# A change to a kernel

A Trainium2 kernel in Tile. Each change is traced through the code before it is run; then its result is given, and at the end why.

## The inputs

From the reference program:

~~~python
D_MODEL = 1024
BATCH = 1
SEQ = 512
DEPTH = 2
GRID_W = 64
CTX_LEN = 256
N_MIXERS = 4
QBLOCK = 128
ROPE_BASE = 10000.0
LN_EPS = 1e-5
RMS_EPS = 1e-6
NEG_INF = -1e30
DEEPNORM_ALPHA = (2.0 * DEPTH) ** 0.25
DEEPNORM_BETA = (8.0 * DEPTH) ** -0.25
MLA_HEADS = 16
MLA_NOPE_DIM = 64
MLA_ROPE_DIM = 32
MLA_V_DIM = 64
MLA_Q_LORA = 384
MLA_KV_LORA = 256
NA_HEADS = 16
NA_HEAD_DIM = 64
NA_ROWS = 8
NA_COLS = 16
NA_QCOLS = 16
NA_KCOLS = 32
DIFF_HEADS = 8
DIFF_HEAD_DIM = 64
SWA_HEADS = 16
SWA_KV_HEADS = 4
SWA_HEAD_DIM = 64
SWA_WINDOW = 128
FFN_HIDDEN = 2816
FFN_CONV = 3
kernel_name = 'hybrid_diffusion_prefix_trunk'
~~~

The reference program's inputs, by name, type and shape:

~~~text
x: float32 [1, 512, 1024]
c: float32 [1, 1024]
ctx: float32 [1, 256, 1024]
c_ctx: float32 [1024]
ada_w: float32 [2, 1024, 6144]
ada_b: float32 [2, 6144]
ln1_g: float32 [2, 1024]
ln1_b: float32 [2, 1024]
ln2_g: float32 [2, 1024]
ln2_b: float32 [2, 1024]
ffn_w_in: float32 [2, 1024, 5632]
ffn_conv_w: float32 [2, 3, 5632]
ffn_conv_b: float32 [2, 5632]
ffn_w_out: float32 [2, 2816, 1024]
mla_w_in: float32 [1, 1024, 672]
mla_q_norm: float32 [1, 384]
mla_kv_norm: float32 [1, 256]
mla_w_qb: float32 [1, 384, 1536]
mla_w_kvb: float32 [1, 256, 2048]
mla_w_o: float32 [1, 1024, 1024]
na_w_qkv: float32 [1, 1024, 3072]
na_rpb: float32 [1, 16, 15, 31]
na_w_o: float32 [1, 1024, 1024]
diff_w_qkv: float32 [0, 1024, 3072]
diff_lambda: float32 [0, 4, 64]
diff_subln: float32 [0, 128]
diff_w_o: float32 [0, 1024, 1024]
swa_w_qkv: float32 [0, 1024, 1536]
swa_sinks: float32 [0, 16]
swa_w_o: float32 [0, 1024, 1024]
~~~

## The kernel

This version passes the check below.

~~~python
from contextlib import ExitStack
import concourse.bass as bass
import concourse.tile as tile
from concourse import mybir
from concourse.masks import make_identity
from concourse._compat import with_exitstack
F32 = mybir.dt.float32
F32R = mybir.dt.float32r
AF = mybir.ActivationFunctionType
ALU = mybir.AluOpType
AX = mybir.AxisListType
PSUM = bass.MemoryType.PSUM
DRAM = bass.MemoryType.DRAM
D = 1024
S = 512
C = 256
T = S + C
NH = 16
KD = D // 128
FC = 22
ALPHA = 4.0 ** 0.25
LN_EPS = 1e-5
RMS_EPS = 1e-6
MLA_SCALE = 96.0 ** -0.5
NA_SCALE = 64.0 ** -0.5
GEOM = (0, 1, 1, 2)
BAND = (0, 64, 192, 256)
NVK = ((0, 1), (6, 7), (7, 8), (2, 3))
RPB = 15 * 31
PAD = 32
def f(ap):
    return ap.bitcast(F32)
def chunks(ap, k):
    return ap.rearrange("p (k n) -> p k n", k=k)
@with_exitstack
def trunk(ctx, tc, x, cx, cc, ada_w, ada_b, vec, ln1_g, ln1_b, ln2_g, ln2_b, w_in, w_out, m_in, m_qb,
          m_kvb, m_o, n_qkv, n_rpb, n_o, cs, kcs, msk, out, tap=None):
    nc = tc.nc
    tap = tap or (lambda *a: None)
    def pool(name, bufs=1, side=None, space=None):
        kw = {}
        if side:
            kw["side"] = side
        if space is not None:
            kw["space"] = space
        es = ExitStack()
        p = es.enter_context(tc.tile_pool(name=name, bufs=bufs, **kw))
        return p, es.close
    const, _c0 = pool("const")
    ctx.callback(_c0)
    dram, _c1 = pool("scr", space=DRAM)
    ctx.callback(_c1)
    small, _c2 = pool("small", bufs=4)
    ctx.callback(_c2)
    rawp, _c3 = pool("rawp")
    ctx.callback(_c3)
    vt = const.tile([128, vec.shape[1]], F32, name="vt")
    cct = const.tile([128, KD, 2], F32, name="cct")
    nc.sync.dma_start(cct, cc)
    nc.sync.dma_start(vt, vec)
    ident = const.tile([128, 128], F32, name="ident")
    make_identity(nc, ident)
    sil = const.tile([128, KD, 32], F32, name="sil")
    nc.vector.memset(sil, 0.0)
    nc.scalar.activation(sil[:, :, 0:2], cct, AF.Silu)
    mhalf = const.tile([128, 1], F32, name="mhalf")
    nc.vector.memset(mhalf, -0.5)
    fmp = const.tile([128, 2, 3, 2, 16], F32, name="fmp")
    comb = const.tile([128, 3, 2, 2, 8], F32, name="comb")
    QN, KN, LNV, CW, CB = 0, 3, 5, 5 + 64, 5 + 64 + 264
    def lnv(layer, which):
        return vt[:, LNV + (layer * 4 + which) * 8:LNV + (layer * 4 + which) * 8 + 8]
    gates = dram.tile([2, 2, 2, D], F32, name="gates")
    resid = dram.tile([3, T, D], F32, name="resid")
    rp = dram.tile([NH * RPB + 2 * PAD], F32, name="rp")
    zrow = const.tile([1, PAD], F32, name="zrow")
    nc.vector.memset(zrow, 0.0)
    def load(src, n=2048):
        raw = rawp.tile([128, 2048], F32, name="raw", tag="raw", bufs=2)
        last_load[0] = nc.sync.dma_start(raw[:, :n], src).ins
        return raw
    last_load = [None]
    def unit(src, n=2048, p=None, tag="w", bufs=3, eng="p", size=None):
        raw = load(src, n)
        p = p or stream
        hi = p.tile([128, size or 2048], F32R, name=tag + "h", tag=tag + "h", bufs=bufs)
        lo = p.tile([128, size or 2048], F32R, name=tag + "l", tag=tag + "l", bufs=bufs)
        for a in range(0, n, 1024):
            b = min(a + 1024, n)
            nc.scalar.copy(hi[:, a:b], raw[:, a:b])
        for i, a in enumerate(range(0, n, 512)):
            b = min(a + 512, n)
            e = nc.gpsimd if eng == "p" or (eng == "m" and i % 3 == 0) else nc.vector
            e.tensor_tensor(lo[:, a:b], raw[:, a:b], f(hi[:, a:b]), op=ALU.subtract)
        return hi, lo
    def mm3(ps, ah, al, bh, bl, start, stop):
        nc.tensor.matmul(ps, ah, bh, start=start, stop=False)
        nc.tensor.matmul(ps, ah, bl, start=False, stop=False)
        nc.tensor.matmul(ps, al, bh, start=False, stop=stop)
    ada_sb = {}
    def ada_begin(layer, g):
        sb = adap.tile([128, 512], F32, name="adasb", tag="adasb", bufs=1)
        src = bass.AP(tensor=ada_b.tensor, offset=ada_b.offset + (layer * 3 + g) * 2048,
                      ap=[[512, 4], [0, 32], [1, 512]])
        nc.sync.dma_start(sb, src)
        ada_sb[layer, g] = sb
    def ada_rows(layer, g, k0, k1, psp):
        sb = ada_sb[layer, g]
        ps = psp.tile([128, 512], F32, name="adaps", tag="pj", bufs=1)
        for k in range(k0, k1):
            raw = load(ada_w[layer, g, k])
            for j in range(4):
                nc.tensor.matmul(ps[32 * j:32 * j + 32, :], sil[:, k, :], raw[:, 512 * j:512 * j + 512],
                                 start=(k == k0), stop=(k == k1 - 1), tile_position=(0, 32 * j),
                                 skip_group_check=True)
        nc.vector.tensor_tensor(sb, ps, sb, op=ALU.add)
    def ada_end(layer, g, psp):
        sb = ada_sb[layer, g]
        tr = psp.tile([128, 4, 128], F32, name="adatr", tag="pj", bufs=1)
        for i in range(4):
            nc.tensor.transpose(tr[:, i, :], sb[:, 128 * i:128 * i + 128], ident)
        for s in range(2):
            nc.vector.tensor_copy(fmp[:, layer, g, s, :].rearrange("p (j i) -> p j i", j=4),
                                  tr.rearrange("p i (j r) -> p j i r", r=32)[:, :, :, s])
        for s in range(2):
            for j in range(2):
                p = 32 * (j if g == 1 else j + 2) + s
                if g:
                    nc.sync.dma_start(gates[layer, g - 1, s:s + 1, 512 * j:512 * j + 512], sb[p:p + 1, :])
    def ada_pieces():
        for layer, g in ((0, 1), (0, 2), (1, 0), (1, 1), (1, 2)):
            for k in range(0, KD, 2):
                def piece(layer=layer, g=g, k=k):
                    if k == 0:
                        ada_begin(layer, g)
                    ada_rows(layer, g, k, k + 2, ps1)
                    if k == KD - 2:
                        ada_end(layer, g, ps1)
                yield piece
    def combine(slot, layer, which, sc, sh):
        for s in range(2):
            a1 = small.tile([128, 8], F32, name="a1", tag="a1")
            nc.vector.tensor_scalar(a1, sc[:, s], 1.0, None, op0=ALU.add)
            nc.vector.tensor_tensor(comb[:, slot, s, 0], lnv(layer, which), a1, op=ALU.mult)
            nc.vector.tensor_tensor(a1, lnv(layer, which + 1), a1, op=ALU.mult)
            nc.vector.tensor_tensor(comb[:, slot, s, 1], a1, sh[:, s], op=ALU.add)
    def bcast(p, src, tag):
        t = p.tile([128, D], F32, name="bc_" + tag, tag=tag, bufs=1)
        nc.sync.dma_start(t, src.to_broadcast([128, D]))
        return t
    opool, close_o = pool("o0", side="left")
    o = opool.tile([128, 8, T], F32, name="o")
    cpool, close_c = pool("c0", side="right")
    cqh = cpool.tile([128, 3, T], F32R, name="cqh")
    cql = cpool.tile([128, 3, T], F32R, name="cql")
    ckh = cpool.tile([128, 2, T], F32R, name="ckh")
    ckl = cpool.tile([128, 2, T], F32R, name="ckl")
    kph = cpool.tile([128, T], F32R, name="kph")
    kpl = cpool.tile([128, T], F32R, name="kpl")
    adap, close_ada = pool("adap", side="right")
    p0, close_p0 = pool("p0", side="left")
    psA, close_psA = pool("psA", space=PSUM)
    ah = p0.tile([128, KD, T], F32R, name="ah")
    al = p0.tile([128, KD, T], F32R, name="al")
    ada_begin(0, 0)
    ada_rows(0, 0, 0, KD, psA)
    ada_end(0, 0, psA)
    kct = p0.tile([128, 4, 2, 16], F32, name="kct")
    nc.sync.dma_start(kct, kcs)
    xT = o
    win = []
    def load_x(t):
        xt = p0.tile([128, D], F32, name="xt", tag="xt", bufs=2)
        nc.sync.dma_start(xt, x[t * 128:t * 128 + 128] if t < 4 else cx[(t - 4) * 128:(t - 4) * 128 + 128])
        for hf in range(2):
            tr = psA.tile([128, 4, 128], F32, name="xtr", tag="tr", bufs=2)
            for i in range(4):
                k = hf * 4 + i
                nc.tensor.transpose(tr[:, i, :], xt[:, k * 128:k * 128 + 128], ident)
            nc.scalar.copy(xT[:, hf * 4:hf * 4 + 4, t * 128:t * 128 + 128], tr)
    load_x(0)
    for c0, c1 in ((0, 3), (3, 6), (6, 8)):
        n = (c1 - c0) * 672
        win.append(unit(m_in[:, c0 * 672:c1 * 672], n, p=p0, tag="wi", eng="m"))
    with tc.issue_after(last_load[0]):
        for t in range(1, 6):
            load_x(t)
    sc1 = p0.tile([128, 2, 8], F32, name="sc1")
    nc.vector.tensor_scalar(sc1, fmp[:, 0, 0, :, 8:16], 1.0, None, op0=ALU.add)
    sh1 = fmp[:, 0, 0, :, 0:8]
    for t in range(6):
        s = int(t >= 4)
        tl = slice(t * 128, t * 128 + 128)
        for k in range(KD):
            nc.vector.tensor_scalar(xT[:, k, tl], xT[:, k, tl], sc1[:, s, k:k + 1], sh1[:, s, k:k + 1],
                                    op0=ALU.mult, op1=ALU.add)
        nc.scalar.copy(ah[:, :, tl], xT[:, :, tl])
        nc.gpsimd.tensor_tensor(al[:, :, tl], xT[:, :, tl], f(ah[:, :, tl]), op=ALU.subtract)
        pq = psA.tile([128, 384], F32, name="pq", tag="pq", bufs=2)
        pk = psA.tile([128, 288], F32, name="pk", tag="pk", bufs=2)
        for k in range(KD):
            wh, wl = win[k // 3]
            base = (k % 3) * 672
            st, sp = k == 0, k == KD - 1
            mm3(pq, ah[:, k, tl], al[:, k, tl], wh[:, base:base + 384], wl[:, base:base + 384], st, sp)
            mm3(pk, ah[:, k, tl], al[:, k, tl], wh[:, base + 384:base + 672], wl[:, base + 384:base + 672],
                st, sp)
        junk = p0.tile([128, 384], F32, name="junk", tag="junk", bufs=2)
        ss = small.tile([128, 2], F32, name="ss", tag="ss")
        nc.scalar.activation(junk, pq, AF.Square, accum_out=ss[:, 0:1])
        nc.scalar.activation(junk[:, :256], pk[:, :256], AF.Square, accum_out=ss[:, 1:2])
        nc.gpsimd.tensor_scalar(ss[:, 0:1], ss[:, 0:1], 1.0 / 384, RMS_EPS, op0=ALU.mult, op1=ALU.add)
        nc.gpsimd.tensor_scalar(ss[:, 1:2], ss[:, 1:2], 1.0 / 256, RMS_EPS, op0=ALU.mult, op1=ALU.add)
        nc.gpsimd.tensor_tensor(ss, ss, mhalf.to_broadcast([128, 2]), op=ALU.pow)
        nt = p0.tile([128, 5, 128], F32, name="nt", tag="nt", bufs=2)
        nc.scalar.activation(nt[:, 0:3], pq, AF.Copy, scale=ss[:, 0:1])
        nc.scalar.activation(nt[:, 3:5], pk[:, :256], AF.Copy, scale=ss[:, 1:2])
        ke = p0.tile([128, 4, 32], F32, name="ke", tag="ke", bufs=2)
        if t < 4:
            x1, x2 = pk[:, 256:272], pk[:, 272:288]
            co, si = kct[:, t, 0], kct[:, t, 1]
            kw = p0.tile([128, 4, 16], F32, name="kw", tag="kw", bufs=2)
            nc.vector.tensor_tensor(kw[:, 0], x1, co, op=ALU.mult)
            nc.vector.tensor_tensor(kw[:, 1], x2, si, op=ALU.mult)
            nc.vector.tensor_tensor(kw[:, 2], x2, co, op=ALU.mult)
            nc.vector.tensor_tensor(kw[:, 3], x1, si, op=ALU.mult)
            for i in range(4):
                nc.gpsimd.tensor_tensor(ke[:, i, 0:16], kw[:, 0], kw[:, 1], op=ALU.subtract)
                nc.gpsimd.tensor_tensor(ke[:, i, 16:32], kw[:, 2], kw[:, 3], op=ALU.add)
        else:
            nc.gpsimd.memset(ke, 0.0)
            nc.vector.tensor_copy(ke[:, 0], pk[:, 256:288])
            nc.vector.tensor_copy(ke[:, 2], pk[:, 256:288])
        t1 = psA.tile([128, 4, 128], F32, name="t1", tag="tr", bufs=2)
        t2 = psA.tile([128, 4, 128], F32, name="t2", tag="tr", bufs=2)
        for i in range(5):
            nc.tensor.transpose((t1 if i < 3 else t2)[:, i % 3, :], nt[:, i], ident)
        nc.tensor.transpose(t2[:, 2, :], ke.rearrange("p a b -> p (a b)"), ident)
        for i in range(5):
            ps = (t1 if i < 3 else t2)[:, i % 3, :]
            g = vt[:, (QN + i if i < 3 else KN + i - 3):(QN + i if i < 3 else KN + i - 3) + 1]
            dh, dl = (cqh[:, i, tl], cql[:, i, tl]) if i < 3 else (ckh[:, i - 3, tl], ckl[:, i - 3, tl])
            nc.scalar.activation(dh, ps, AF.Copy, scale=g)
            nc.vector.scalar_tensor_tensor(dl, ps, g, f(dh), op0=ALU.mult, op1=ALU.subtract)
        nc.scalar.copy(kph[:, tl], t2[:, 2, :])
        nc.vector.tensor_tensor(kpl[:, tl], t2[:, 2, :], f(kph[:, tl]), op=ALU.subtract)
    tap("cqh", cqh)
    tap("ckh", ckh)
    close_p0()
    close_psA()
    p1, close_p1 = pool("p1", side="left")
    ps1, close_ps1 = pool("ps1", space=PSUM)
    cst = p1.tile([128, 2, S], F32, name="cst")
    nc.sync.dma_start(cst, cs)
    kt = [[[p1.tile([128, T], F32R, name=f"k{par}{b}{n}") for n in "hl"] for par in range(2)] for b in range(2)]
    for b in range(2):
        for par, rows in ((0, slice(64, 128)), (1, slice(0, 64))):
            nc.gpsimd.tensor_copy(kt[b][par][0][rows], f(kph[rows]))
            nc.vector.tensor_copy(kt[b][par][1][rows], f(kpl[rows]))
    vts, qs, es, pts, wkv, wqb, raws = {}, {}, {}, {}, {}, {}, {}
    def w_load(g, which):
        src = m_kvb if which == "k" else m_qb
        for part in range(2 if which == "k" else 3):
            raw = p1.tile([128, 512], F32, name="wr", tag="wr", bufs=3)
            nc.sync.dma_start(raw, src[g, :, part * 512:part * 512 + 512])
            raws[g, which, part] = raw
    def w_split(g, which, part, eng=None):
        n = 1024 if which == "k" else 1536
        if part == 0:
            d = wkv if which == "k" else wqb
            d[g] = [p1.tile([128, n], F32R, name="w" + which + i, tag="w" + which + i, bufs=1) for i in "hl"]
        hi, lo = (wkv if which == "k" else wqb)[g]
        sl = slice(part * 512, part * 512 + 512)
        raw = raws[g, which, part]
        nc.scalar.copy(hi[:, sl], raw)
        (eng or nc.gpsimd).tensor_tensor(lo[:, sl], raw, f(hi[:, sl]), op=ALU.subtract)
    def v_tile(g, t, tag="pj"):
        kvh, kvl = wkv[g]
        tl = slice(t * 128, t * 128 + 128)
        ps = ps1.tile([128, 4, 64], F32, name="vps", tag=tag, bufs=2 if tag == "tr" else 1)
        for c in range(2):
            b = c * 512 + 256
            mm3(ps, ckh[:, c, tl], ckl[:, c, tl], kvh[:, b:b + 256], kvl[:, b:b + 256], c == 0, c == 1)
        v = p1.tile([128, 4, 128], F32R, name="v", tag="v", bufs=9)
        nc.scalar.copy(v[:, :, 0:64], ps)
        nc.vector.tensor_tensor(v[:, :, 64:128], ps, f(v[:, :, 0:64]), op=ALU.subtract)
        vts[g, t] = v
    def k_part(hp, part, tag="pj"):
        a, n = ((0, 512), (512, 256))[part]
        kvh, kvl = wkv[hp // 2]
        ps = ps1.tile([128, 512], F32, name="kps", tag=tag, bufs=2 if tag == "tr" else 1)
        for c in range(2):
            b = c * 512 + (hp % 2) * 128
            mm3(ps[:, :n], kvh[:, b:b + 128], kvl[:, b:b + 128], ckh[:, c, a:a + n], ckl[:, c, a:a + n],
                c == 0, c == 1)
        sides = ((0, slice(0, 64)), (1, slice(64, 128)))
        for par, rows in sides:
            nc.scalar.copy(kt[hp % 2][par][0][rows, a:a + n], ps[rows, :n])
        for par, rows in sides:
            kh, kl = kt[hp % 2][par]
            nc.vector.tensor_tensor(kl[rows, a:a + n], ps[rows, :n], f(kh[rows, a:a + n]), op=ALU.subtract)
    def q_part(h, part, tag="pj"):
        a, n = ((0, 512), (512, 256))[part]
        qwh, qwl = wqb[h // 4]
        if part == 0:
            qs[h] = [p1.tile([128, m], F32R, name=nm, tag=nm, bufs=2)
                     for nm, m in (("rh", S), ("rl", S), ("qh", T), ("ql", T))]
        rh, rl, qh, ql = qs[h]
        ps = ps1.tile([128, 512], F32, name="qps", tag=tag, bufs=2 if tag == "tr" else 1)
        for c in range(3):
            b = (c * 4 + h % 4) * 128
            mm3(ps[:, :n], qwh[:, b:b + 128], qwl[:, b:b + 128], cqh[:, c, a:a + n], cql[:, c, a:a + n],
                c == 0, c == 2)
        nc.scalar.activation(qh[:, a:a + n], ps[:, :n], AF.Copy, scale=MLA_SCALE)
        if part == 0:
            rt = p1.tile([128, S], F32, name="rt", tag="rt", bufs=1)
            nc.vector.tensor_tensor(rt, ps, cst[:, h % 2], op=ALU.mult)
            nc.scalar.copy(rh, rt)
            nc.gpsimd.tensor_tensor(rl, rt, f(rh), op=ALU.subtract)
        nc.vector.scalar_tensor_tensor(ql[:, a:a + n], ps[:, :n], MLA_SCALE, f(qh[:, a:a + n]), op0=ALU.mult,
                                       op1=ALU.subtract)
    def score(h, qg, i):
        rh, rl, qh, ql = qs[h]
        kh, kl = kt[h // 2 % 2][h % 2]
        n = T if qg < 2 else C
        tl = slice(qg * 256 + i * 128, qg * 256 + i * 128 + 128)
        ps = ps1.tile([128, 1024], F32, name="sc", tag="sc", bufs=2)
        if qg < 2:
            mm3(ps[:, 0:512], rh[:, tl], rl[:, tl], kh[:, 0:512], kl[:, 0:512], True, True)
        mm3(ps[:, n - 256:n], qh[:, tl], ql[:, tl], kh[:, 512:768], kl[:, 512:768], True, True)
        st = small.tile([128, 4], F32, name="st", tag="st", bufs=8)
        nc.vector.tensor_reduce(st[:, 0:1], ps[:, :n], axis=AX.X, op=ALU.max, negate=True)
        es[h, qg, i] = [p1.tile([128, T], F32, name="e", tag="e", bufs=4), st, ps, n]
    def expo(h, qg, i):
        e, st, ps, n = es[h, qg, i]
        nc.scalar.activation(e[:, :n], ps[:, :n], AF.Exp, bias=st[:, 0:1], scale=1.0, accum_out=st[:, 1:2])
    def unit_sum(h, qg, i):
        e, st, ps, n = es[h, qg, i]
        nc.vector.reciprocal(st[:, 2:3], st[:, 1:2])
        nc.gpsimd.tensor_scalar(e[:, :n], e[:, :n], st[:, 2:3], 1.0, op0=ALU.mult, op1=ALU.mult)
    def tran(h, qg, u):
        tr = ps1.tile([128, 2, 256], F32, name="ptr", tag="tr", bufs=2)
        for kk in range(2):
            for i in range(2):
                b = (u * 2 + kk) * 128
                nc.tensor.transpose(tr[:, kk, i * 128:i * 128 + 128], es[h, qg, i][0][:, b:b + 128], ident)
        ph = p1.tile([128, 2, 256], F32R, name="ph", tag="ph", bufs=4)
        pl = p1.tile([128, 2, 256], F32R, name="pl", tag="pl", bufs=4)
        pts[h, qg, u] = ph, pl, tr
    def tran_hi(h, qg, u):
        ph, pl, tr = pts[h, qg, u]
        nc.scalar.copy(ph, tr)
    def tran_lo(h, qg, u):
        ph, pl, tr = pts[h, qg, u]
        nc.vector.tensor_tensor(pl, tr, f(ph), op=ALU.subtract)
    pvs = {}
    def pval(h, qg, u):
        kp = 3 if qg < 2 else 1
        if u == 0:
            pvs[h, qg] = ps1.tile([128, 256], F32, name="pv", tag="pv", bufs=1)
        pv = pvs[h, qg]
        ph, pl, _ = pts[h, qg, u]
        for j, pt in ((0, ph), (1, pl)):
            for kk in range(2):
                t = u * 2 + kk if qg < 2 else 4 + kk
                nc.tensor.matmul(pv, vts[h // 4, t][:, h % 4, :], pt[:, kk], start=(u == 0 and j == 0 and kk == 0),
                                 stop=(u == kp - 1 and j == 1 and kk == 1))
    def pout(h, qg):
        pv = pvs[h, qg]
        rows = slice(64 * (h % 2), 64 * (h % 2) + 64)
        other = slice(64 * (1 - h % 2), 64 * (1 - h % 2) + 64)
        ot = p1.tile([128, 256], F32, name="ot", tag="ot", bufs=2)
        nc.scalar.copy(ot[rows], pv[other])
        nc.vector.tensor_tensor(o[rows, h // 2, qg * 256:qg * 256 + 256], pv[rows], ot[rows], op=ALU.add)
    pieces = ada_pieces()
    ada = lambda: next(pieces)()
    def fills(h, qg):
        g, r, n = h // 4, h % 4, h + 1
        q0 = lambda: q_part(n, 0)
        q1 = lambda: q_part(n, 1)
        k0 = lambda: k_part(n // 2, 0)
        k1 = lambda: k_part(n // 2, 1)
        v = lambda t, gg=g: (lambda: v_tile(gg, t))
        wl = lambda w: (lambda: w_load(g + 1, w))
        ws = lambda w, p: (lambda: w_split(g + 1, w, p))
        F = {(0, 0): ([v(3), v(4)], [v(5), q0]), (0, 1): ([q1], [ada]), (0, 2): ([], [ada]),
             (1, 0): ([q0], [q1]), (1, 1): ([k0], [k1]), (1, 2): ([wl("k"), ada], [ws("k", 0)]),
             (2, 0): ([q0, ws("k", 1)], [q1, wl("q")]), (2, 1): ([v(0, g + 1), ws("q", 0)], [ada, ws("q", 1)]),
             (2, 2): ([v(1, g + 1)], [ws("q", 2)]),
             (3, 0): ([q0], [q1]), (3, 1): ([k0], [k1]), (3, 2): ([v(2, g + 1)], [ada])}[r, qg]
        if g == 3:
            last = {(1, 2): ([ada], []), (2, 0): ([q0], [q1]), (2, 1): ([], [ada]), (2, 2): ([], []),
                    (3, 0): ([], []), (3, 1): ([], []), (3, 2): ([], [ada])}
            F = last.get((r, qg), F)
        return F
    w_load(0, "k")
    w_load(0, "q")
    man = tc.manual_schedule()
    man.__enter__()
    w_split(0, "k", 0, nc.vector)
    w_split(0, "k", 1, nc.vector)
    for part in range(3):
        w_split(0, "q", part, nc.vector)
    k_part(0, 0, "tr")
    k_part(0, 1, "pj")
    q_part(0, 0, "tr")
    q_part(0, 1, "tr")
    v_tile(0, 0, "pj")
    v_tile(0, 1, "tr")
    v_tile(0, 2, "pv")
    order = [(h, qg) for h in range(NH) for qg in range(3)]
    for n, cur in enumerate(order + [None]):
        prev = order[n - 1] if n else None
        un = 0 if prev is None else (3 if prev[1] < 2 else 1)
        f1, f2 = fills(*cur) if cur else ([], [])
        if cur:
            score(*cur, 0)
            expo(*cur, 0)
        if prev:
            tran(*prev, 0)
            tran_hi(*prev, 0)
        if cur:
            score(*cur, 1)
        if un > 1:
            tran(*prev, 1)
            tran_hi(*prev, 1)
        if cur:
            expo(*cur, 1)
        if prev:
            tran_lo(*prev, 0)
        if un > 1:
            tran_lo(*prev, 1)
        if cur:
            unit_sum(*cur, 0)
            unit_sum(*cur, 1)
        for x_ in f1:
            x_()
        if prev:
            pval(*prev, 0)
        if un > 1:
            tran(*prev, 2)
            tran_hi(*prev, 2)
            tran_lo(*prev, 2)
            pval(*prev, 1)
        for x_ in f2:
            x_()
        if un > 1:
            pval(*prev, 2)
        if prev:
            pout(*prev)
    man.__exit__(None, None, None)
    tap("o", o)
    close_p1()
    close_ps1()
    close_ada()
    close_c()
    stream, close_stream = pool("stream", side="right")
    ctx.callback(close_stream)
    for slot, layer, which, pc, ph_ in ((0, 0, 0, 2, 1), (1, 0, 2, 0, 0), (2, 1, 0, 2, 1)):
        src = layer + (slot == 1)
        sc = fmp[:, src, pc, :, 8 * (slot == 1):8 * (slot == 1) + 8]
        sh = fmp[:, src, ph_, :, (0 if slot == 1 else 8):(8 if slot == 1 else 16)]
        combine(slot, layer, which, sc, sh)
    def norm(z):
        st = small.tile([128, 2, 6], F32, name="bn", tag="bn")
        for i in range(2):
            nc.vector.bn_stats(st[:, i], z[:, 512 * i:512 * i + 512])
        mv = small.tile([128, 2], F32, name="mv", tag="mv")
        nc.vector.bn_aggr(mv, st)
        rs = small.tile([128, 1], F32, name="rs", tag="rs")
        nc.gpsimd.tensor_scalar(rs, mv[:, 1:2], LN_EPS, 1.0, op0=ALU.add, op1=ALU.mult)
        nc.gpsimd.tensor_tensor(rs, rs, mhalf, op=ALU.pow)
        nc.vector.tensor_scalar(z, z, mv[:, 0:1], rs, op0=ALU.subtract, op1=ALU.mult)
    def to_features(z, t, s, slot, dh, dl, wp, psp, trtag):
        ft = wp.tile([128, D], F32, name="ft", tag="ut1" if slot == 1 else "ft", bufs=2)
        ft = chunks(ft, KD)
        for hf in range(2):
            tr = psp.tile([128, 4, 128], F32, name="ltr", tag=trtag, bufs=2)
            for i in range(4):
                k = hf * 4 + i
                nc.tensor.transpose(tr[:, i, :], z[:, k * 128:k * 128 + 128], ident)
            for i in range(4):
                k = hf * 4 + i
                nc.scalar.activation(ft[:, k], tr[:, i, :], AF.Identity, bias=comb[:, slot, s, 1, k:k + 1],
                                     scale=comb[:, slot, s, 0, k:k + 1])
        if slot == 1 and t < 4:
            src = ft.rearrange("p k (h n) -> p k h n", h=8)
            dh, dl = (w[:, :, 0:S].rearrange("p k (h t n) -> p t k h n", h=8, t=4)[:, t] for w in (dh, dl))
        else:
            tl = slice(t * 128, t * 128 + 128)
            src, dh, dl = ft, dh[:, :, tl], dl[:, :, tl]
        nc.scalar.copy(dh, src)
        nc.gpsimd.tensor_tensor(dl, src, f(dh), op=ALU.subtract)
    apool, close_a = pool("ap", side="right")
    ctx.callback(close_a)
    def new_a():
        return (apool.tile([128, KD, T], F32R, name="a2h", tag="a2h", bufs=1),
                apool.tile([128, KD, T], F32R, name="a2l", tag="a2l", bufs=1))
    def mixer_out(layer, slot, o, w_o, nt, tiles):
        wp, close_wp = pool(f"wo{layer}", side="left")
        psp, close_ps = pool(f"pswo{layer}", space=PSUM)
        xw = wp.tile([128, 2048], F32R, name="xwh"), wp.tile([128, 2048], F32R, name="xwl")
        us = [unit(w_o[u], eng="m") for u in range(3)]
        raw = load(w_o[3])
        nc.scalar.copy(xw[0], raw)
        nc.vector.tensor_tensor(xw[1], raw, f(xw[0]), op=ALU.subtract)
        us.append(xw)
        g1 = [bcast(wp, gates[layer, 0, s:s + 1], f"g1{s}") for s in range(2 if nt > 4 else 1)]
        dh, dl = new_a()
        for t in range(nt):
            s = int(t >= 4)
            tl = slice(t * 128, t * 128 + 128)
            xt = wp.tile([128, D], F32, name="xr", tag="xr", bufs=2)
            nc.sync.dma_start(xt, tiles(t))
            oh = wp.tile([128, 8, 128], F32R, name="oh", tag="oh", bufs=1)
            ol = wp.tile([128, 8, 128], F32R, name="ol", tag="ol", bufs=1)
            nc.scalar.copy(oh, o[:, :, tl])
            nc.vector.tensor_tensor(ol, o[:, :, tl], f(oh), op=ALU.subtract)
            z = wp.tile([128, D], F32, name="z", tag="z", bufs=2)
            for hf in range(2):
                hs = slice(hf * 512, hf * 512 + 512)
                ps = psp.tile([128, 512], F32, name="yps", tag="y", bufs=4)
                for c in range(8):
                    wh, wl = us[c // 2]
                    b = (c % 2) * 1024 + hf * 512
                    mm3(ps, oh[:, c], ol[:, c], wh[:, b:b + 512], wl[:, b:b + 512], c == 0, c == 7)
                nc.vector.tensor_tensor(z[:, hs], ps, g1[s][:, hs], op=ALU.mult)
                if layer == 0:
                    nc.vector.scalar_tensor_tensor(z[:, hs], xt[:, hs], ALPHA, z[:, hs], op0=ALU.mult,
                                                   op1=ALU.add)
                else:
                    nc.vector.tensor_tensor(z[:, hs], xt[:, hs], z[:, hs], op=ALU.add)
            norm(z)
            to_features(z, t, s, slot, dh, dl, wp, psp, "tr")
            nc.sync.dma_start(resid[layer * 2, tl], z)
        close_wp()
        close_ps()
        return dh, dl
    def ffn(layer, ah, al, nt, out_slot, groups):
        n_tok = nt * 128
        wp, close_wp = pool(f"ff{layer}", side="left")
        psp, close_ps = pool(f"psff{layer}", space=PSUM)
        g2 = [bcast(wp, gates[layer, 1, s:s + 1], f"g2{s}") for s in range(2 if nt > 4 else 1)]
        def affine(g, b, scaled):
            eg, eb = bcast(wp, g, "eg"), bcast(wp, b, "eb")
            if scaled:
                nc.gpsimd.tensor_scalar(eg, eg, ALPHA, 1.0, op0=ALU.mult, op1=ALU.mult)
                nc.gpsimd.tensor_scalar(eb, eb, ALPHA, 1.0, op0=ALU.mult, op1=ALU.mult)
            return eg, eb
        acc = wp.tile([128, nt, D], F32, name="acc")
        hs_, e2 = {}, []
        def up(c):
            wh, wl = unit(w_in[layer, c], eng="m" if c < 3 else "p")
            cw = vt[:, CW + (layer * FC + c) * 6:CW + (layer * FC + c) * 6 + 6]
            cb = vt[:, CB + (layer * FC + c) * 2:CB + (layer * FC + c) * 2 + 2]
            pl = [psp.tile([128, 512], F32, name=f"u{i}", tag=f"u{i}", bufs=2) for i in range(2)]
            segs = [(0, 512, [pl[0], pl[1]])]
            if nt > 4:
                pc = psp.tile([128, 512], F32, name="uc", tag="uc", bufs=2)
                segs.append((512, 256, [pc[:, 0:256], pc[:, 256:512]]))
            ut = [wp.tile([128, D], F32, name=f"ut{i}", tag=f"ut{i}", bufs=2)[:, :n_tok] for i in range(2)]
            for a, n, ps in segs:
                for i in (1, 0):
                    for k in range(KD):
                        b = k * 256 + i * 128
                        mm3(ps[i], wh[:, b:b + 128], wl[:, b:b + 128], ah[:, k, a:a + n], al[:, k, a:a + n],
                            k == 0, k == KD - 1)
                for i in (1, 0):
                    u, p = ut[i][:, a:a + n], ps[i]
                    nc.scalar.activation(u, p, AF.Identity, bias=cb[:, i:i + 1],
                                         scale=cw[:, 3 * i + 1:3 * i + 2])
                    nc.vector.scalar_tensor_tensor(u[:, 1:], p[:, :n - 1], cw[:, 3 * i:3 * i + 1], u[:, 1:],
                                                   op0=ALU.mult, op1=ALU.add)
                    nc.vector.scalar_tensor_tensor(u[:, :n - 1], p[:, 1:], cw[:, 3 * i + 2:3 * i + 3],
                                                   u[:, :n - 1], op0=ALU.mult, op1=ALU.add)
            nc.scalar.activation(ut[1], ut[1], AF.Silu)
            if layer == 0:
                hm = wp.tile([128, n_tok], F32, name="hm", tag="hm", bufs=1)
                nat = [z[:, 0:S].rearrange("p (t r h c) -> p r t h c", t=4, r=2, h=8) for z in ut]
                prm = hm[:, 0:S].rearrange("p (t h r c) -> p r t h c", t=4, r=2, h=8)
                for r in range(2):
                    nc.vector.tensor_tensor(prm[:, r], nat[0][:, r], nat[1][:, r], op=ALU.mult)
                nc.vector.tensor_tensor(hm[:, S:], ut[0][:, S:], ut[1][:, S:], op=ALU.mult)
            else:
                hm = ut[0]
                nc.vector.tensor_tensor(hm, ut[0], ut[1], op=ALU.mult)
            hh = wp.tile([128, n_tok], F32R, name="hh", tag="hh", bufs=4)
            hl = wp.tile([128, n_tok], F32R, name="hl", tag="hl", bufs=4)
            nc.scalar.copy(hh, hm)
            nc.vector.tensor_tensor(hl, hm, f(hh), op=ALU.subtract)
            hs_[c] = hh, hl
        wo = {}
        def fold(t, eg, eb):
            s = int(t >= 4)
            a = acc[:, t]
            rt = wp.tile([128, D], F32, name="rr", tag="rr", bufs=1)
            if layer == 0 and t < 4:
                for r in range(2):
                    for hb in range(8):
                        nc.sync.dma_start(rt[hb * 16 + r * 8:hb * 16 + r * 8 + 8],
                                          resid[0, t * 128 + r * 64 + hb * 8:t * 128 + r * 64 + hb * 8 + 8])
            else:
                nc.sync.dma_start(rt, resid[layer * 2, t * 128:t * 128 + 128])
            nc.gpsimd.tensor_tensor(a, a, g2[s], op=ALU.mult)
            nc.vector.tensor_tensor(rt, rt, eg, op=ALU.mult)
            nc.gpsimd.tensor_tensor(a, a, eb, op=ALU.add)
            nc.gpsimd.tensor_tensor(a, a, rt, op=ALU.add)
        def down(gi):
            c0, c1 = groups[gi]
            last = gi == len(groups) - 1
            ws = {}
            for c in range(c0, c1, 2):
                ws[c] = unit(w_out[layer, c // 2])
            if last:
                a2 = new_a() if out_slot is not None else None
            for t in range(nt):
                s = int(t >= 4)
                tl = slice(t * 128, t * 128 + 128)
                a = acc[:, t]
                for hf in range(2):
                    sl = slice(hf * 512, hf * 512 + 512)
                    ps = psp.tile([128, 512], F32, name="ops", tag="u1" if last and hf else "tr", bufs=2)
                    for c in range(c0, c1):
                        hh, hl = hs_[c]
                        wh, wl = ws[c - (c - c0) % 2]
                        b = ((c - c0) % 2) * 1024 + hf * 512
                        mm3(ps, hh[:, tl], hl[:, tl], wh[:, b:b + 512], wl[:, b:b + 512], c == c0, c == c1 - 1)
                    if gi == 0:
                        nc.scalar.copy(a[:, sl], ps)
                    elif not last:
                        nc.vector.tensor_tensor(a[:, sl], ps, a[:, sl], op=ALU.add)
                    else:
                        nc.vector.tensor_tensor(ps, ps, g2[s][:, sl], op=ALU.mult)
                        nc.vector.tensor_tensor(a[:, sl], ps, a[:, sl], op=ALU.add)
                if last:
                    norm(a)
                    if out_slot is not None:
                        to_features(a, t, s, out_slot, a2[0], a2[1], wp, psp, "u0")
                    if out_slot is None or t < 4:
                        nc.vector.tensor_tensor(a, a, e2[0][0], op=ALU.mult)
                        nc.gpsimd.tensor_tensor(a, a, e2[0][1], op=ALU.add)
                        if out_slot is None:
                            nc.sync.dma_start(out[tl], a)
                        else:
                            for r in range(2):
                                for hb in range(8):
                                    nc.sync.dma_start(
                                        resid[1, t * 128 + r * 64 + hb * 8:t * 128 + r * 64 + hb * 8 + 8],
                                        a[hb * 16 + r * 8:hb * 16 + r * 8 + 8])
            if gi == len(groups) - 2:
                e1 = affine(ln1_g[layer:layer + 1], ln1_b[layer:layer + 1], True)
                for t in range(nt):
                    fold(t, *e1)
                e2.append(affine(ln2_g[layer:layer + 1], ln2_b[layer:layer + 1], out_slot is not None))
            return a2 if last else None
        done = 0
        res = None
        for c in range(FC):
            up(c)
            while done < len(groups) and (groups[done][1] <= c or c == FC - 1):
                res = down(done)
                done += 1
        close_wp()
        close_ps()
        return res
    GR0 = [(i, i + 2) for i in range(0, 18, 2)] + [(18, 22)]
    a2 = mixer_out(0, 0, o, m_o, 6,
                   lambda t: x[t * 128:t * 128 + 128] if t < 4 else cx[(t - 4) * 128:(t - 4) * 128 + 128])
    tap("a2h", a2[0])
    close_o()
    a3 = ffn(0, a2[0], a2[1], 6, 1, GR0)
    tap("a3h", a3[0])
    ah, al = a3
    o1pool, close_o1 = pool("o1", side="left")
    o = o1pool.tile([128, 8, S], F32, name="on")
    p4, close_p4 = pool("p4", side="left")
    ps4, close_ps4 = pool("ps4", space=PSUM)
    nc.sync.dma_start(rp[0:PAD], zrow[0, :])
    nc.sync.dma_start(rp[PAD + NH * RPB:], zrow[0, :])
    nc.sync.dma_start(rp[PAD:PAD + NH * RPB], n_rpb)
    mt = p4.tile([128, 3, 2, 32], F32, name="mt")
    nc.sync.dma_start(mt, msk)
    vb = {}
    def na_v(g, wh, wl):
        for t, a in ((0, 0), (1, 128), (2, 256), (3, 384), (4, S), (5, S + 128)):
            ps = ps4.tile([128, 4, 64], F32, name="vps", tag="pj", bufs=2)
            for k in range(KD):
                mm3(ps, ah[:, k, a:a + 128], al[:, k, a:a + 128], wh[:, k * 256:k * 256 + 256],
                    wl[:, k * 256:k * 256 + 256], k == 0, k == KD - 1)
            v = p4.tile([128, 4, 128], F32R, name="vn", tag="vn", bufs=13)
            nc.scalar.copy(v[:, :, 0:64], ps)
            nc.vector.tensor_tensor(v[:, :, 64:128], ps, f(v[:, :, 0:64]), op=ALU.subtract)
            vb[g, t] = v
        for i in range(3):
            v = p4.tile([128, 4, 128], F32R, name="vn", tag="vn", bufs=13)
            nc.vector.tensor_copy(v[0:64], f(vb[g, i][64:128]))
            nc.scalar.copy(v[64:128], f(vb[g, i + 1][0:64]))
            vb[g, 6 + i] = v
    def na_qk(hp, wh, wl):
        res = []
        q1 = [p4.tile([128, 4, 128], F32R, name=f"q1{i}", tag=f"q1{i}", bufs=1) for i in range(2)]
        q2 = [p4.tile([128, 4, 128], F32R, name=f"q2{i}", tag=f"q2{i}", bufs=1) for i in range(2)]
        kk = [p4.tile([128, T], F32R, name=f"kk{i}", tag=f"kk{i}", bufs=2) for i in range(2)]
        ps = ps4.tile([128, 512], F32, name="qp", tag="pj", bufs=2)
        for k in range(KD):
            mm3(ps, wh[:, k * 256:k * 256 + 128], wl[:, k * 256:k * 256 + 128], ah[:, k, 0:S], al[:, k, 0:S],
                k == 0, k == KD - 1)
        pv = ps.rearrange("p (j n) -> p j n", j=4)
        for i in range(2):
            me, ot = slice(64 * i, 64 * i + 64), slice(64 - 64 * i, 128 - 64 * i)
            qs = p4.tile([128, 4, 128], F32, name="qs", tag="qs", bufs=1)
            nc.vector.tensor_scalar(qs[me], pv[me], NA_SCALE, None, op0=ALU.mult)
            nc.scalar.copy(q1[i][me], qs[me])
            nc.vector.tensor_tensor(q2[i][me], qs[me], f(q1[i][me]), op=ALU.subtract)
            nc.scalar.copy(q1[i][ot], f(q1[i][me]))
            nc.vector.tensor_copy(q2[i][ot], f(q2[i][me]))
        for a, n in ((0, 512), (512, 256)):
            ps = ps4.tile([128, 512], F32, name="kp", tag="pj", bufs=2)
            for k in range(KD):
                b = k * 256 + 128
                mm3(ps[:, :n], wh[:, b:b + 128], wl[:, b:b + 128], ah[:, k, a:a + n], al[:, k, a:a + n],
                    k == 0, k == KD - 1)
            for i in range(2):
                me, ot = slice(64 * i, 64 * i + 64), slice(64 - 64 * i, 128 - 64 * i)
                nc.scalar.copy(kk[i][me, a:a + n], ps[me, :n])
                nc.vector.tensor_tensor(kk[i][ot, a:a + n], ps[me, :n], f(kk[i][me, a:a + n]), op=ALU.subtract)
        return q1, q2, kk
    def na_head(h, qk):
        q1, q2, kk = (z[h % 2] for z in qk)
        br = p4.tile([128, 272], F32, name="br", tag="br", bufs=2)
        for hb in range(2):
            src = bass.AP(tensor=rp.tensor, offset=rp.offset + PAD + (h + 1) * RPB - 7 * 31 - 265 + 1 + 8 * hb,
                          ap=[[31, 8], [1, 8], [1, 265]])
            nc.sync.dma_start(br[64 * hb:64 * hb + 64, 0:265], src)
        bm = p4.tile([128, 3, 256], F32, name="bm", tag="bm", bufs=2)
        for gm in range(3):
            w = br[:, 248 + 8 * gm:]
            src = bass.AP(tensor=w.tensor, offset=w.offset, ap=[w.ap[0], [-8, 4], [-31, 8], [-1, 8]])
            dst = bm[:, gm].rearrange("p (a m c) -> p a m c", a=4, m=8)
            mv = [mt[:, gm, i].rearrange("p (a c) -> p a c", a=4).unsqueeze(2).to_broadcast([128, 4, 8, 8])
                  for i in range(2)]
            nc.gpsimd.tensor_tensor(dst, src, mv[0], op=ALU.mult)
            nc.gpsimd.tensor_tensor(dst, dst, mv[1], op=ALU.add)
        rows = slice(64 * (h % 2), 64 * (h % 2) + 64)
        other = slice(64 - 64 * (h % 2), 128 - 64 * (h % 2))
        for jj in range(2):
            pv = ps4.tile([128, 2, 256], F32, name="pvn", tag="pv", bufs=2)
            for j in (2 * jj, 2 * jj + 1):
                ps = ps4.tile([128, 512], F32, name="scn", tag="sc", bufs=2)
                bd = kk[:, BAND[j]:BAND[j] + 256]
                nc.tensor.matmul(ps[:, 0:256], q1[:, j], bd, start=True, stop=False)
                nc.tensor.matmul(ps[:, 0:256], q2[:, j], bd, start=False, stop=True)
                nc.tensor.matmul(ps[:, 256:512], q1[:, j], kk[:, 512:768], start=True, stop=False)
                nc.tensor.matmul(ps[:, 256:512], q2[:, j], kk[:, 512:768], start=False, stop=True)
                nc.vector.tensor_tensor(ps[:, 0:256], ps[:, 0:256], bm[:, GEOM[j]], op=ALU.add)
                st = small.tile([128, 4], F32, name="st", tag="st", bufs=8)
                nc.vector.tensor_reduce(st[:, 0:1], ps, axis=AX.X, op=ALU.max)
                nc.vector.tensor_scalar(st[:, 1:2], st[:, 0:1], -1.0, None, op0=ALU.mult)
                e = p4.tile([128, 512], F32, name="en", tag="en", bufs=3)
                nc.scalar.activation(e, ps, AF.Exp, bias=st[:, 1:2], scale=1.0, accum_out=st[:, 2:3])
                nc.vector.reciprocal(st[:, 3:4], st[:, 2:3])
                nc.gpsimd.tensor_scalar(e, e, st[:, 3:4], 1.0, op0=ALU.mult, op1=ALU.mult)
                tr = ps4.tile([128, 4, 128], F32, name="trn", tag="tr", bufs=2)
                for i in range(4):
                    nc.tensor.transpose(tr[:, i, :], e[:, i * 128:i * 128 + 128], ident)
                pt = p4.tile([128, 4, 2, 128], F32R, name="pt", tag="pt", bufs=2)
                nc.scalar.copy(pt[:, :, 0], tr)
                nc.vector.tensor_tensor(pt[:, :, 1], tr, f(pt[:, :, 0]), op=ALU.subtract)
                keys = [NVK[j][0], NVK[j][1], 4, 5]
                for i in range(4):
                    nc.tensor.matmul(pv[:, j % 2, :], vb[h // 4, keys[i]][:, h % 4, :], pt[:, i],
                                     start=(i == 0), stop=(i == 3))
            ot = p4.tile([128, 2, 256], F32, name="otn", tag="otn", bufs=1)
            nc.scalar.copy(ot[rows], pv[other])
            nc.vector.tensor_tensor(ot[rows], pv[rows], ot[rows], op=ALU.add)
            dst = o[rows, h // 2, :].rearrange("p (r b c) -> p b r c", r=8, b=8)
            for j in range(2):
                jb = 2 * (2 * jj + j)
                nc.gpsimd.tensor_tensor(dst[:, jb:jb + 2],
                                        ot[rows, j, 0:128].rearrange("p (b r c) -> p b r c", b=2, r=8),
                                        ot[rows, j, 128:256].rearrange("p (b r c) -> p b r c", b=2, r=8),
                                        op=ALU.add)
    for g in range(4):
        wh, wl = unit(n_qkv[3 * g])
        na_v(g, wh, wl)
        for hp in (2 * g, 2 * g + 1):
            wh, wl = unit(n_qkv[3 * g + 1 + hp % 2])
            qk = na_qk(hp, wh, wl)
            for h in (2 * hp, 2 * hp + 1):
                na_head(h, qk)
    tap("on", o)
    close_p4()
    close_ps4()
    a4 = mixer_out(1, 2, o, n_o, 4, lambda t: resid[1, t * 128:t * 128 + 128])
    close_o1()
    ffn(1, a4[0], a4[1], 4, None, GR0)
def layout(i):
    import numpy as np
    g = lambda n: np.asarray(i[n])
    con = np.ascontiguousarray
    col = lambda v: v.reshape(-1, 128).T
    r = {}
    r["x"] = con(g("x").reshape(S, D))
    r["cx"] = con(g("ctx").reshape(C, D))
    r["cc"] = con(np.stack([g("c").reshape(KD, 128).T, g("c_ctx").reshape(KD, 128).T], -1))
    r["ada_w"] = con(g("ada_w").reshape(2, KD, 128, 3, 2048).transpose(0, 3, 1, 2, 4))
    r["ada_b"] = con(g("ada_b"))
    v = [col(g("mla_q_norm")[0]), col(g("mla_kv_norm")[0])]
    for l in range(2):
        v += [col(g(n)[l]) for n in ("ln1_g", "ln1_b", "ln2_g", "ln2_b")]
    for l in range(2):
        v.append(g("ffn_conv_w")[l].reshape(3, 2, FC, 128).transpose(3, 2, 1, 0).reshape(128, -1))
    for l in range(2):
        v.append(g("ffn_conv_b")[l].reshape(2, FC, 128).transpose(2, 1, 0).reshape(128, -1))
    r["vec"] = con(np.concatenate(v, 1))
    for n in ("ln1_g", "ln1_b", "ln2_g", "ln2_b"):
        r[n] = con(g(n))
    r["w_in"] = con(g("ffn_w_in").reshape(2, KD, 128, 2, FC, 128).transpose(0, 4, 2, 1, 3, 5)).reshape(2, FC, 128, 2048)
    r["w_out"] = con(g("ffn_w_out").reshape(2, 11, 2, 128, D).transpose(0, 1, 3, 2, 4)).reshape(2, 11, 128, 2048)
    r["m_in"] = con(g("mla_w_in")[0].reshape(KD, 128, 672).transpose(1, 0, 2)).reshape(128, -1)
    qb = g("mla_w_qb")[0].reshape(3, 128, NH, 96)
    sw = list(range(80, 96)) + list(range(64, 80))
    ev = list(range(96)) + sw
    od = list(range(64, 96)) + sw + list(range(64))
    qb = np.stack([qb[:, :, h][:, :, ev if h % 2 == 0 else od] for h in range(NH)], 2)
    r["m_qb"] = con(qb.reshape(3, 128, 4, 4, 128).transpose(2, 1, 0, 3, 4)).reshape(4, 128, 1536)
    kv = g("mla_w_kvb")[0].reshape(2, 128, 4, 4, 2, 64)
    r["m_kvb"] = con(kv.transpose(2, 1, 0, 4, 3, 5)).reshape(4, 128, 1024)
    r["m_o"] = con(g("mla_w_o")[0].reshape(4, 2, 128, D).transpose(0, 2, 1, 3)).reshape(4, 128, 2048)
    w = g("na_w_qkv")[0].reshape(KD, 128, 3, D)
    us = []
    for u in range(4):
        us.append(w[:, :, 2, 256 * u:256 * u + 256])
        for p in (2 * u, 2 * u + 1):
            us.append(np.concatenate([w[:, :, 0, 128 * p:128 * p + 128], w[:, :, 1, 128 * p:128 * p + 128]], -1))
    r["n_qkv"] = con(np.stack(us).transpose(0, 2, 1, 3)).reshape(12, 128, 2048)
    r["n_rpb"] = con(g("na_rpb").reshape(NH, RPB)[:, ::-1]).reshape(-1)
    r["n_o"] = con(g("na_w_o")[0].reshape(4, 2, 128, D).transpose(0, 2, 1, 3)).reshape(4, 128, 2048)
    t = np.arange(S)
    inv = np.float32(10000.0) ** (-np.arange(8, dtype=np.float32) / 8)
    ang = np.concatenate([(t // 64).astype(np.float32)[:, None] * inv, (t % 64).astype(np.float32)[:, None] * inv], -1)
    co, si = np.cos(ang).astype(np.float32), np.sin(ang).astype(np.float32)
    one = np.ones((64, S), np.float32)
    pe = np.concatenate([co.T, co.T, -si.T, si.T], 0)
    r["cs"] = con(np.stack([np.concatenate([one, pe]), np.concatenate([pe, one])], 1) * np.float32(MLA_SCALE))
    r["kcs"] = con(np.stack([co, si], 1).reshape(4, 128, 2, 16).transpose(1, 0, 2, 3))
    m = np.zeros((128, 3, 2, 32), np.float32)
    for gi, j in enumerate((0, 1, 3)):
        st = min(max(16 * j - 8, 0), 32)
        for p in range(128):
            qc = 16 * j + 8 * (p // 64) + p % 8
            ws = min(max(qc - 8, 0), 48)
            kc = st + np.arange(32)
            ok = (kc >= ws) & (kc < ws + 16)
            m[p, gi, 0] = ok
            m[p, gi, 1] = np.where(ok, 0.0, -1e30)
    r["msk"] = m
    return r
ORDER = ["x", "cx", "cc", "ada_w", "ada_b", "vec", "ln1_g", "ln1_b", "ln2_g", "ln2_b", "w_in", "w_out", "m_in",
         "m_qb", "m_kvb", "m_o", "n_qkv", "n_rpb", "n_o", "cs", "kcs", "msk"]
def kernel(**inputs):
    import numpy as np
    import concourse.bacc as bacc
    from concourse.bass_utils import run_bass_kernel_spmd
    arrays = layout(inputs)
    nc = bacc.Bacc("TRN2", target_bir_lowering=False, num_devices=1)
    args = [nc.dram_tensor(n, arrays[n].shape, mybir.dt.from_np(arrays[n].dtype), kind="ExternalInput").ap()
            for n in ORDER]
    out = nc.dram_tensor("out", (S, D), F32, kind="ExternalOutput").ap()
    with tile.TileContext(nc, schedule_with_timeline_sim=True) as tc:
        trunk(tc, *args, out)
    r = run_bass_kernel_spmd(nc, [{n: arrays[n] for n in ORDER}], core_ids=[0])
    return np.asarray(r.results[0]["out"]).reshape(1, S, D)
~~~

## The check

Each version is built for the chip and then run in the instruction-level simulator with its race detector on. The run must end, and the outputs must be finite and agree with the reference within bounds. A version can fail by a data race, a semaphore race, a deadlock, NaN or inf, wrong values, a read of memory that it has not written, or a refusal by the build. The simulator fills memory that was never written with NaN and refuses most reads of bytes that still belong to an earlier tile. Tile gives a tile its slot at its first write; tiles of one tag take their slots in the order in which the code first writes them, while other ready work may be reordered; a deadlock over slots is found when the kernel is built.

## Change 1, to the kernel above

~~~diff
--- before.py
+++ after.py
@@ -134,9 +134,8 @@
                     if k == 0:
                         ada_begin(layer, g)
                     ada_rows(layer, g, k, k + 2, ps1)
-                    if k == KD - 2:
-                        ada_end(layer, g, ps1)
                 yield piece
+            yield lambda layer=layer, g=g: ada_end(layer, g, ps1)
     def combine(slot, layer, which, sc, sh):
         for s in range(2):
             a1 = small.tile([128, 8], F32, name="a1", tag="a1")
@@ -373,26 +372,26 @@
         nc.scalar.copy(ot[rows], pv[other])
         nc.vector.tensor_tensor(o[rows, h // 2, qg * 256:qg * 256 + 256], pv[rows], ot[rows], op=ALU.add)
     pieces = ada_pieces()
-    ada = lambda: next(pieces)()
+    def ada():
+        x_ = next(pieces, None)
+        if x_:
+            x_()
     def fills(h, qg):
         g, r, n = h // 4, h % 4, h + 1
-        q0 = lambda: q_part(n, 0)
-        q1 = lambda: q_part(n, 1)
-        k0 = lambda: k_part(n // 2, 0)
-        k1 = lambda: k_part(n // 2, 1)
-        v = lambda t, gg=g: (lambda: v_tile(gg, t))
-        wl = lambda w: (lambda: w_load(g + 1, w))
-        ws = lambda w, p: (lambda: w_split(g + 1, w, p))
-        F = {(0, 0): ([v(3), v(4)], [v(5), q0]), (0, 1): ([q1], [ada]), (0, 2): ([], [ada]),
-             (1, 0): ([q0], [q1]), (1, 1): ([k0], [k1]), (1, 2): ([wl("k"), ada], [ws("k", 0)]),
-             (2, 0): ([q0, ws("k", 1)], [q1, wl("q")]), (2, 1): ([v(0, g + 1), ws("q", 0)], [ada, ws("q", 1)]),
-             (2, 2): ([v(1, g + 1)], [ws("q", 2)]),
-             (3, 0): ([q0], [q1]), (3, 1): ([k0], [k1]), (3, 2): ([v(2, g + 1)], [ada])}[r, qg]
-        if g == 3:
-            last = {(1, 2): ([ada], []), (2, 0): ([q0], [q1]), (2, 1): ([], [ada]), (2, 2): ([], []),
-                    (3, 0): ([], []), (3, 1): ([], []), (3, 2): ([], [ada])}
-            F = last.get((r, qg), F)
-        return F
+        end = g == 3
+        q0 = lambda: n < NH and q_part(n, 0)
+        q1 = lambda: n < NH and q_part(n, 1)
+        k0 = lambda: n < NH and k_part(n // 2, 0)
+        k1 = lambda: n < NH and k_part(n // 2, 1)
+        v = lambda t, gg=g + 1: (lambda: gg < 4 and v_tile(gg, t))
+        wl = lambda w: (lambda: end or w_load(g + 1, w))
+        ws = lambda w, p: (lambda: end or w_split(g + 1, w, p))
+        return {(0, 0): ([v(4, g)], [v(5, g)], [q0]), (0, 1): ([q1], [], [ada]), (0, 2): ([], [ada], []),
+                (1, 0): ([q0], [q1], []), (1, 1): ([k0], [k1], [wl("k")]),
+                (1, 2): ([ada], [ws("k", 0)], [ws("k", 1)]),
+                (2, 0): ([q0], [q1], [wl("q")]), (2, 1): ([ada], [v(0)], [ws("q", 0)]),
+                (2, 2): ([v(1), ws("q", 1)], [ada], [ws("q", 2)]),
+                (3, 0): ([q0], [q1], []), (3, 1): ([k0], [k1], []), (3, 2): ([ada], [v(2)], [v(3)])}[r, qg]
     w_load(0, "k")
     w_load(0, "q")
     man = tc.manual_schedule()
@@ -408,17 +407,26 @@
     v_tile(0, 0, "pj")
     v_tile(0, 1, "tr")
     v_tile(0, 2, "pv")
+    v_tile(0, 3, "tr")
+    carry = []
+    def run(items):
+        for x_ in items:
+            x_()
     order = [(h, qg) for h in range(NH) for qg in range(3)]
     for n, cur in enumerate(order + [None]):
         prev = order[n - 1] if n else None
         un = 0 if prev is None else (3 if prev[1] < 2 else 1)
-        f1, f2 = fills(*cur) if cur else ([], [])
+        f1, f2, f3 = fills(*cur) if cur else ([], [], [])
         if cur:
             score(*cur, 0)
             expo(*cur, 0)
+        run(carry)
+        carry = []
+        run(f1)
         if prev:
             tran(*prev, 0)
             tran_hi(*prev, 0)
+            tran_lo(*prev, 0)
         if cur:
             score(*cur, 1)
         if un > 1:
@@ -426,15 +434,12 @@
             tran_hi(*prev, 1)
         if cur:
             expo(*cur, 1)
-        if prev:
-            tran_lo(*prev, 0)
+            unit_sum(*cur, 0)
         if un > 1:
             tran_lo(*prev, 1)
+        run(f2)
         if cur:
-            unit_sum(*cur, 0)
             unit_sum(*cur, 1)
-        for x_ in f1:
-            x_()
         if prev:
             pval(*prev, 0)
         if un > 1:
@@ -442,12 +447,12 @@
             tran_hi(*prev, 2)
             tran_lo(*prev, 2)
             pval(*prev, 1)
-        for x_ in f2:
-            x_()
+        run(f3)
         if un > 1:
-            pval(*prev, 2)
-        if prev:
+            carry = [lambda p_=prev: pval(*p_, 2), lambda p_=prev: pout(*p_)]
+        elif prev:
             pout(*prev)
+    run(carry)
     man.__exit__(None, None, None)
     tap("o", o)
     close_p1()
~~~

### Trace

1. Hunks in order.
 - `ada_pieces`: `ada_end(layer, g, ps1)` leaves the k == 6 piece and becomes its own piece, `yield lambda layer=layer, g=g: ada_end(...)`. Touches `pj`, `adasb`, `fmp`, `gates`.
 - `ada`: `next(pieces, None)`, run only if a piece exists.
 - `fills`: three lists per unit, guards `n < NH`, `gg < 4`, `end or`. Touches `pj`, `v` (9 slots), `wr` (3), `wk*`, `wq*` (1 each), `rh`/`rl`/`qh`/`ql` (2 each), `kt`.
 - Prologue: `v_tile(0, 3, "tr")`, a `carry` list and `run`.
 - Loop head: carry and f1 move before `tran(*prev, 0)`; `tran_lo(*prev, 0)` follows at once.
 - Loop middle: `unit_sum(*cur, 0)` earlier, f2 before `unit_sum(*cur, 1)`.
 - Loop end: f3, then `pval(*prev, 2)` and `pout` are deferred through `carry`. Touches `pv` (1 bank), `ph`/`pl` (4 slots).

2. Do the deferred `pval(*p_, 2)` and `pout` bind the right unit, and can the one `pv` slot block? The defaults `p_=prev` fix the unit. Unit (0,0) is prev at n=1: u=0 and u=1 run there, u=2 and `pout` run at n=2 in `run(carry)`. The next `pv` tile is first written by `pval((0,1), 0)` later at n=2, after `pout` has been issued, so the slot's release lies earlier in code order. For qg=2, `un` is 1 and `elif prev: pout(*prev)` finishes in the same trip. At `None`, the carry of (15,1) runs first, then (15,2) ends through `elif`. Closed. The open accumulation group is alone in its bank, so the PSUM rule on `first_mm` is met.

3. Do `ph`/`pl` run out? A unit makes at most three pairs, and the fourth slot is spare. Pair u=2 of unit n-2 is read by the carry before `tran_hi(*prev, 0)` of unit n-1 and before its later pairs are written. Closed.

4. Does the `tr` tag with two banks block? At a middle trip: ptr0 has hi and lo issued at once; ptr1 takes the other bank and is finished by `tran_lo(*prev, 1)`; ptr2 comes after. Every reader that frees a bank stands earlier in the code. In the prologue, `kps`, two `qps`, `vps(0,1)` and `vps(0,3)` are each evacuated inside their own function. Closed.

5. Does `v` overflow its 9 slots? v(0..2, g+1) fill slots 7 to 9 at (2,1), (2,2) and (3,2) f2. v(3, g+1) in (3,2) f3 is the tenth and needs v(g,0). The last reader of v(g,0) is `pval((4g+3,1), 0)`, since qg=2 takes `4 + kk`. That pval is issued in trip (3,2) before `run(f3)`. v(4) and v(5) of the next group need v(g,1) and v(g,2), read by the u=0 and u=1 pvals of that same trip. Closed.

6. Weights. `wl("k")` at (1,1) f3 fills two `wr` slots; the splits at (1,2) f2 and f3 read them. The overwritten `wk` was last read by `k_part(2g+1)` at (1,1) f1 and f2, before the split, and by v(5,g) at (0,0). `wl("q")` at (2,0) f3 takes three `wr` slots after the k splits. `ws("q", 0)` at (2,1) f3 follows the last group-g `q_part` (n=4g+3) at (2,0) f2. Part 2 lands at (2,2) f3 and the first use is (3,0) f1. Closed.

7. Is `q_part` or `k_part` late or early? q0 for h+1 takes the `qh` slot of h-1, whose last score is unit (h-1,2), already issued; both parts are done by (r,1). `k_part` fills the other `kt` set, unread until head h+1 with h odd. `v(0, g+1)` at (2,1) reads `wkv[g+1]` split at (1,2). For n = 16 the guards skip. Closed.

8. `unit_sum(*cur, 0)` follows `expo(*cur, 0)`, and `e` is transposed a trip later. Four `e` slots cover two units, and the oldest was fully transposed by its last `tran` in the prior trip (`tran(*prev, 2)`, or `tran(*prev, 0)` for qg=2). Closed.

9. Are there as many `ada` calls as pieces? Pieces: five (layer, g) pairs, k = 0, 2, 4, 6 gives four each, plus the new `yield lambda` inside the outer loop: 5 × 5 = 25. The older form had 20. Calls in the new table per group: (0,1) f3, (0,2) f2, (1,2) f1, (2,1) f1, (2,2) f2, (3,2) f1. That is 6. Other entries hold none. Four groups, with no g == 3 exception, give 24. The prologue, the `None` trip (`([], [], [])`) and the lines after `man.__exit__` call none.

10. Which piece is lost? Pieces 1-5 are (0,1), 6-10 (0,2), 11-15 (1,0), 16-20 (1,1), 21-25 (1,2). Call 24, at h=15, qg=2, runs the k=6 rows of (1,2). Piece 25, `ada_end(1, 2, ps1)`, is never drawn. `next(pieces, None)` guards against too many calls, not too few, so nothing complains in Python.

11. What did piece 25 write? `tensor_copy(fmp[:, layer, g, s, :]...)` for layer=1, g=2, and the DMA into `gates[1, 1, ...]`. Does anything else write them? `ada_end` is the only writer of either, and its other calls are (0,0), (0,1), (0,2), (1,0), (1,1). `fmp` has no memset. No other line closes the gap.

12. Who reads them? `combine` with slot 2: `src = layer + (slot == 1)` = 1, `pc` = 2, so `sc = fmp[:, 1, 2, :, 0:8]`. `nc.vector.tensor_scalar(a1, sc[:, s], 1.0, ...)` reads eight fp32 columns nobody wrote. Then `ffn(1, ...)` broadcasts `gates[layer, 1, s:s + 1]`, that is `gates[1, 1, 0]`, also unwritten DRAM. The values would reach `comb` slot 2, `a4` and `out`.

13. Slots 0 and 1 read fmp[0,2], fmp[0,1] and fmp[1,0], all written by calls up to 15, so they are sound. Splitting `ada_end` from its rows is itself harmless: `adasb` lives on across pieces and the next `ada_begin` comes after the end piece.

14. Weighing: the reordering, slots, banks and guards close. The count of 24 against 25 does not, and it holds on every schedule because it is fixed when Python traces the kernel. The forecast is a read of never-written memory: `fmp[:, 1, 2]` in `combine`, then `gates[1, 1]`. The NaN fill would also carry NaN to the output if the read itself were let through, which is the second candidate.

Verdict before the run: it reads memory that it has not written, or goes out of bounds (chance of passing: 3 in 100).

### Result

The version read memory that it had not written, or went out of bounds.

~~~text
RuntimeError: Attempt to read data for sbuf tensor fmp_80 (id: 11) accessed memory that's uninitialized
~~~

## Trying a fix

Steps 9 to 12 found this fault. The message's `fmp_80` is the tile `fmp`, likely at columns `fmp[:, 1, 2]`: the 25th piece, `ada_end(1, 2, ps1)`, is never drawn by the 24 calls of `ada`. The same omission leaves `gates[1, 1]` unwritten.

~~~diff
--- before.py
+++ after.py
@@ -454,4 +454,5 @@
             pout(*prev)
     run(carry)
+    run(pieces)
     man.__exit__(None, None, None)
     tap("o", o)
~~~

`run(pieces)` draws what the 24 calls leave, the piece `ada_end(1, 2, ps1)`, while `ps1` and `adap` are still open. It writes `fmp[:, 1, 2]` and `gates[1, 1]` before `combine` and `ffn` read them. Its `adatr` takes the one `pj` bank, whose last tile was already added into `adasb`, so no slot is added. The remaining risk is a fault in the reordered loop that the first one hid; the slot orders recounted leave none visible. Chance of passing: 92 in 100.

The patched version passed the check.

The pass confirms that the one undrawn piece was the fault and that no second fault stops the check; the patched version was not run on a chip. The patch is a cure: the values are now computed. It gives up only the interleaving of `ada_end(1, 2, ps1)`, which now follows the last unit. A seventh `ada` in the table, say in the empty second list of (0, 1), would also draw it.

## Why change 1 failed

The deciding rule is the check's own: a version can fail by a read of memory that it has not written. A piece runs only when something draws it from the generator, and a default in `next` covers too many calls only. Before the change `ada_end` sat inside the k = 6 piece, so 20 calls met 20 pieces. A chip would be harmed too: by the code, layer 1's FFN scale and gate are never stored, so stale bytes would be used (not run).

The trace in hindsight. Step 9 decided it by its count, and steps 10 to 12 carried the lost piece to its readers. The message confirms `fmp` as the unwritten tensor but names no instruction. The read of `gates[1, 1]`, named second, was not reached, and the patched version lacks that fault as well, since the same lost piece writes it. The pass of the patched version, which keeps the deferred `pval` and `pout`, the moved splits and the `v` order, supports the closings of steps 2 to 8 in the simulator only.

To carry over. When work handed out by a generator is split into more pieces, recount the yields against every call that draws one, and check what the last piece writes; a default in `next` hides surplus calls but leaves a shortfall silent.
